# Moving the norm gain from the weights to the activations, with the first-pair schedule, Strassen operand buffers and weight-slot assignment reworked around it

A Trainium2 kernel in Tile, reviewed for correctness before it was run.

## The reference

~~~python
import jax, jax.numpy as jnp
from jax import lax
import numpy as np
D_MODEL = 1024
BATCH = 1
SEQ = 1024
DEPTH = 1
DEC_BATCH = 8
DEC_SEQ = 4
PAST_LEN = 8192
PAGE_SIZE = 128
D_MIX = D_MODEL
D_CONV = D_MIX // 2
CONV_HEADS = 8
D_POOL = D_MIX - D_CONV
POOL_WINDOWS = (2, 4, 8, 16)
N_POOL_GROUPS = len(POOL_WINDOWS)
POOL_GC = D_POOL // N_POOL_GROUPS
POOL_MAX = max(POOL_WINDOWS)
CONV_W = 3
D_IN = 4 * D_CONV + 2 * D_POOL
EPS = 1e-6
kernel_name = "hymba_conv_pool_decoder_step"
def _rmsnorm(x, g):
    xf = x.astype(jnp.float32)
    r = lax.rsqrt(jnp.mean(xf * xf, axis=-1, keepdims=True) + EPS)
    return (xf * r).astype(x.dtype) * g
def _mixer(h, conv_buf, pool_buf, n_past, w_in, conv_w, pool_w, pool_scale, w_out):
    bsz, s, _ = h.shape
    proj = jnp.einsum('bsd,de->bse', h, w_in)
    b_g, c_g, u, z_a, v, z_b = jnp.split(
        proj, [D_CONV, 2 * D_CONV, 3 * D_CONV, 4 * D_CONV, 4 * D_CONV + D_POOL], axis=-1)
    cu = c_g * u
    up = jnp.concatenate([conv_buf.astype(cu.dtype), cu], axis=1)
    yc = conv_w[0] * up[:, 0:s]
    for k in range(1, CONV_W):
        yc = yc + conv_w[k] * up[:, k:k + s]
    y_a = b_g * yc * jax.nn.silu(z_a)
    new_conv = up[:, -(CONV_W - 1):]
    vp = jnp.concatenate([pool_buf.astype(v.dtype), v], axis=1)
    vpf = vp.astype(jnp.float32)
    cs = jnp.concatenate([jnp.zeros((bsz, 1, D_POOL), jnp.float32),
                          jnp.cumsum(vpf, axis=1)], axis=1)
    cs_end = cs[:, POOL_MAX:POOL_MAX + s]
    pos = n_past + jnp.arange(s, dtype=jnp.int32) + 1
    means = []
    for gi, w in enumerate(POOL_WINDOWS):
        sl = slice(gi * POOL_GC, (gi + 1) * POOL_GC)
        wsum = cs_end[..., sl] - cs[:, POOL_MAX - w:POOL_MAX - w + s, sl]
        cnt = jnp.minimum(pos, w).astype(jnp.float32)[None, :, None]
        means.append(wsum / cnt)
    mean = jnp.concatenate(means, axis=-1)
    pooled = (mean - v.astype(jnp.float32)).astype(v.dtype)
    pooled = pooled.reshape(bsz, s, N_POOL_GROUPS, POOL_GC)
    pooled = jnp.einsum('bsgc,gcd->bsgd', pooled, pool_w).reshape(bsz, s, D_POOL)
    y_b = pooled * pool_scale * jax.nn.silu(z_b)
    new_pool = vp[:, -(POOL_MAX - 1):]
    y = jnp.einsum('bse,ed->bsd', jnp.concatenate([y_a, y_b], axis=-1), w_out)
    return y, new_conv, new_pool
def setup_inputs(seed: int = 0) -> dict:
    key = jax.random.key(seed)
    ks = jax.random.split(key, 12)
    f32 = jnp.float32
    x_prompt = jax.random.normal(ks[0], (BATCH, SEQ, D_MODEL), f32)
    x_sample = jax.random.normal(ks[1], (DEC_BATCH, DEC_SEQ, D_MODEL), f32)
    state_conv = jax.random.normal(ks[2], (DEPTH, DEC_BATCH, CONV_W - 1, D_CONV), f32)
    state_pool = jax.random.normal(ks[3], (DEPTH, DEC_BATCH, POOL_MAX - 1, D_POOL), f32)
    norm_g = 1.0 + 0.02 * jax.random.normal(ks[4], (DEPTH, D_MODEL), f32)
    w_in = jax.random.normal(ks[5], (DEPTH, D_MODEL, D_IN), f32) * D_MODEL ** -0.5
    conv_w = jax.random.normal(ks[6], (DEPTH, CONV_W, D_CONV), f32) * CONV_W ** -0.5
    pool_w = jax.random.normal(ks[7], (DEPTH, N_POOL_GROUPS, POOL_GC, POOL_GC), f32) * POOL_GC ** -0.5
    pool_scale = 1.0 + 0.02 * jax.random.normal(ks[8], (DEPTH, D_POOL), f32)
    w_out = jax.random.normal(ks[9], (DEPTH, D_MIX, D_MODEL), f32) * D_MIX ** -0.5
    final_g = 1.0 + 0.02 * jax.random.normal(ks[10], (D_MODEL,), f32)
    return {"x_prompt": x_prompt, "x_sample": x_sample,
            "state_conv": state_conv, "state_pool": state_pool,
            "norm_g": norm_g, "w_in": w_in, "conv_w": conv_w, "pool_w": pool_w,
            "pool_scale": pool_scale, "w_out": w_out, "final_g": final_g}
def reference(x_prompt, x_sample, state_conv, state_pool, norm_g, w_in, conv_w, pool_w,
              pool_scale, w_out, final_g):
    hp, hs = x_prompt, x_sample
    zero_conv = jnp.zeros((BATCH, CONV_W - 1, D_CONV), x_prompt.dtype)
    zero_pool = jnp.zeros((BATCH, POOL_MAX - 1, D_POOL), x_prompt.dtype)
    conv_p, pool_p, conv_s, pool_s = [], [], [], []
    for l in range(DEPTH):
        yp, ncp, npp = _mixer(_rmsnorm(hp, norm_g[l]), zero_conv, zero_pool, 0,
                              w_in[l], conv_w[l], pool_w[l], pool_scale[l], w_out[l])
        ys, ncs, nps = _mixer(_rmsnorm(hs, norm_g[l]), state_conv[l], state_pool[l], PAST_LEN,
                              w_in[l], conv_w[l], pool_w[l], pool_scale[l], w_out[l])
        hp = hp + yp
        hs = hs + ys
        conv_p.append(ncp); pool_p.append(npp); conv_s.append(ncs); pool_s.append(nps)
    y_prompt = _rmsnorm(hp, final_g)
    y_sample = _rmsnorm(hs, final_g)
    new_state_conv_p = jnp.stack(conv_p, axis=0)
    new_state_pool_p = jnp.stack(pool_p, axis=0)
    new_state_conv_s = jnp.stack(conv_s, axis=0)
    new_state_pool_s = jnp.stack(pool_s, axis=0)
    return (y_prompt, y_sample, new_state_conv_p, new_state_pool_p, new_state_conv_s, new_state_pool_s)
_drawn_inputs = setup_inputs
def setup_inputs(seed=0):
    import zlib
    import numpy as np
    out = dict(_drawn_inputs(seed))
    spreads = {}
    factors = {}
    for name, (base, spread) in spreads.items():
        noise = np.random.default_rng([zlib.crc32(name.encode()), seed]).standard_normal(out[name].shape)
        drawn = base * np.exp(spread * noise) if base else spread * noise
        out[name] = __import__('jax').numpy.asarray(drawn.astype(out[name].dtype))
    for name, factor in factors.items():
        out[name] = (out[name] * factor).astype(out[name].dtype)
    return out
~~~

## The kernel before

This version passed the check below.

~~~python
from contextlib import ExitStack
import concourse.bass as bass
import concourse.tile as tile
from concourse import mybir
from concourse._compat import with_exitstack
F32 = mybir.dt.float32
F32R = mybir.dt.float32r
AF = mybir.ActivationFunctionType
ALU = mybir.AluOpType
ET = mybir.EngineType
P = 128
D = 1024
KD = D // P
KH = KD // 2
SEQ = 1024
NB, NS = 8, 4
NSAMP = NB * NS
TOK = SEQ + NSAMP
NT = 3
TN = TOK // NT
NG = 4
NJ = 4
TAPS = 3
PM = 16
NWARM = 10
EPS = 1e-6
PAIRS = [(("v", 0), ("zb", 0)), (("c", 0), ("u", 0)), (("za", 0), ("b", 0)),
         (("v", 3), ("zb", 3)), (("c", 1), ("u", 1)), (("za", 1), ("b", 1)),
         (("v", 2), ("zb", 2)), (("c", 2), ("u", 2)), (("za", 2), ("b", 2)),
         (("v", 1), ("zb", 1)), (("c", 3), ("u", 3)), (("za", 3), ("b", 3))]
NP = len(PAIRS)
M_ORDER = [t for pair in PAIRS for t in pair]
NF = 2
M_BASE = {"b": 0, "c": 512, "u": 1024, "za": 1536, "v": 2048, "zb": 2560}
E_ORDER = [0, 4, 7, 1, 6, 2, 5, 3]
WF = NF * P + 1
NTT = 5
T0 = NTT * P
TC = TOK - T0
NTOK = (TOK + P - 1) // P
C_CW = 0
C_PS = C_CW + TAPS * NJ
C_CNT = C_PS + NG
C_FG = C_CNT + PM
C_ALL = C_FG + KD
@with_exitstack
def trunk(ctx, tc, xt, xres, xct, w_first, w_in, w_out, pool_w, par, fg, sconv, spool,
          yt, yc_out, nconv_p, npool_p, nconv_s, npool_s):
    nc = tc.nc
    cst = ctx.enter_context(tc.tile_pool(name="cst", bufs=1))
    xp = ctx.enter_context(tc.tile_pool(name="xp", bufs=1))
    wp = ctx.enter_context(tc.tile_pool(name="wp", bufs=1))
    tp = ctx.enter_context(tc.tile_pool(name="tp", bufs=9))
    sp = ctx.enter_context(tc.tile_pool(name="sp", bufs=3))
    sm = ctx.enter_context(tc.tile_pool(name="sm", bufs=2))
    ps = ctx.enter_context(tc.tile_pool(name="ps", bufs=8, space=bass.MemoryType.PSUM))
    cols = [slice(n * TN, (n + 1) * TN) for n in range(NT)]
    both = slice(0, 2 * TN)
    MUL, ADD = ALU.mult, ALU.add
    vt = nc.vector.tensor_tensor
    def tmp(name, dtype=F32):
        return tp.tile([P, TOK], dtype, tag="tmp", name=name)
    def snap(name):
        return sp.tile([P, TN], F32, tag="snap", name=name)
    def bank(name):
        return ps.tile([P, 512], F32, tag="ps", name=name)
    def xtile(tag, name):
        return xp.tile([P, 2, KH, TN], F32R, tag=tag, name=name)
    wz = nc.const_aps.tensor(1.0, [P, 512], mybir.dt.bfloat16)
    pw = bank("warm")
    for _ in range(NWARM):
        nc.tensor.matmul(pw, wz[:, 0:P], wz, start=True, stop=True)
    raw = {2: xp.tile([P, KD, TN], F32, tag="xa", name="raw_2"),
           1: xp.tile([P, KD, TN], F32, tag="xc", name="raw_1"),
           0: xp.tile([P, KD, TN], F32, tag="xd", name="raw_0")}
    wfraw = wp.tile([P, KD, WF], F32, tag="wraw", name="wfraw")
    def load_x(n, k, m):
        nc.sync.dma_start(raw[n][:, k:k + m, :], xt[:, n * KD + k:n * KD + k + m, :])
    for k, m in ((0, 1), (1, 1), (2, 1), (3, 1), (4, 2), (6, 2)):
        nc.sync.dma_start(wfraw[:, k:k + m, :], w_first[:, k:k + m, :])
        load_x(2, k, m)
    for n in (0, 1):
        for k in (0, 4):
            load_x(n, k, 4)
    wraw = {}
    def load_w(p):
        t = wp.tile([P, 4, KH * P], F32, tag="wraw", name=f"wraw_{p}")
        nc.sync.dma_start(t, w_in[:, 2 * p - 2:2 * p].rearrange("p t (h k) c -> p (t h) (k c)", h=2))
        wraw[p] = t
    eps = cst.tile([P, 1], F32, name="eps")
    nc.vector.memset(eps, EPS)
    warm = cst.tile([P, 1], F32, name="warm")
    nc.scalar.activation(warm[:, 0:1], eps, AF.Sqrt)
    ones = tmp("ones")[:, :P]
    nc.vector.memset(ones, 1.0)
    one = cst.tile([P, 1], F32, name="one")
    nc.vector.memset(one, 1.0)
    onesr = cst.tile([P, P], F32R, name="onesr")
    nc.vector.tensor_copy(onesr, ones)
    ident = sm.tile([P, 19 * NB], F32, tag="swin", name="ident")[:, :P]
    nc.gpsimd.memset(ident, 0.0)
    nc.gpsimd.affine_select(out=ident, in_=ident, compare_op=ALU.not_equal, fill=1.0, base=0,
                            pattern=[[-1, P]], channel_multiplier=1)
    ss = cst.tile([P, NTOK], F32, name="ss")
    nc.vector.memset(ss, 1.0)
    part = cst.tile([P, C_ALL], F32, name="part")
    scb = cst.tile([P, NJ, 6 * NB], F32, name="scb")
    spb = cst.tile([P, NG, 19 * NB], F32, name="spb")
    vb = cst.tile([P, PM + TOK], F32, name="vb")
    nc.vector.memset(vb[:, 0:PM], 0.0)
    up = cst.tile([P, 2 + TOK], F32, name="up")
    nc.vector.memset(up[:, 0:2], 0.0)
    ncp = cst.tile([P, NJ, 2], F32, name="ncp")
    npp = cst.tile([P, NG, PM - 1], F32, name="npp")
    R = cst.tile([P, TOK], F32, name="R")
    R2 = cst.tile([P, TOK], F32, name="R2")
    gain = cst.tile([P, KD], F32, name="gain")
    def split2(hi, lo, src):
        nc.scalar.activation(hi, src, AF.Copy)
        nc.vector.tensor_tensor(lo, src, hi.bitcast(F32), op=ALU.subtract)
    def split(dst, src):
        split2(dst[:, 0], dst[:, 1], src)
    A11, A12, A22 = xtile("xe", "A11"), xtile("xf", "A12"), xtile("xg", "A22")
    A21 = xtile("xb", "A21")
    pl = [xtile("xh", "pl_0"), xtile("xi", "pl_1")]
    blocks = {(0, 0): A11, (0, 1): A12, (1, 0): A21, (1, 1): A22, (2, 0): pl[0], (2, 1): pl[1]}
    def split_x(n, k, m):
        dst = blocks[n, k // KH]
        ks = slice(k % KH, k % KH + m)
        split2(dst[:, 0, ks], dst[:, 1, ks], raw[n][:, k:k + m])
    w0 = [wp.tile([P, 2, KH, 2 * P], F32R, tag="wt", bufs=5, name=f"w0_{h}") for h in range(2)]
    def prep_w0(k):
        t, q = w0[k // KH], k % KH
        src, g = wfraw[:, k, :2 * P], wfraw[:, k, 2 * P:]
        nc.scalar.activation(t[:, 0, q], src, AF.Copy, scale=g)
        nc.vector.scalar_tensor_tensor(t[:, 1, q], src, g, t[:, 0, q].bitcast(F32),
                                       op0=ALU.mult, op1=ALU.subtract)
    pm = {}
    def project_first(n, k):
        if k == 0:
            for i in range(2):
                pm[i, n] = bank(f"pm_{i}_{n}")[:, :TN]
        for s, (a, b) in enumerate(((0, 0), (1, 0), (0, 1))):
            for i in range(2):
                nc.tensor.matmul(pm[i, n], w0[k // KH][:, a, k % KH, i * P:(i + 1) * P],
                                 blocks[n, k // KH][:, b, k % KH],
                                 start=k == 0 and s == 0, stop=k == KD - 1 and s == 2)
    unit = {}
    tw = {}
    def gain_w(p):
        for k in range(KD):
            t = wraw[p][:, 0::2] if k < KH else wraw[p][:, 1::2]
            t = t[:, :, k % KH * P:(k % KH + 1) * P]
            nc.scalar.activation(t, t, AF.Copy, scale=gain[:, k:k + 1])
    def make_t(p):
        w = wraw[p]
        t = wp.tile([P, 4, KH * P], F32, tag="tw", name=f"tw_{p}")
        nc.vector.tensor_tensor(t[:, 0:2], w[:, 2:4], w[:, 0::2], op=ALU.subtract)
        nc.vector.tensor_tensor(t[:, 2], w[:, 3], t[:, 0], op=ALU.subtract)
        nc.vector.tensor_tensor(t[:, 3], w[:, 1], t[:, 2], op=ALU.subtract)
        tw[p] = t
    def make_unit(p, u):
        t = wp.tile([P, 2, 2, KH * P], F32R, tag="wt", bufs=5, name=f"w{u}_{p}")
        src = {"a": wraw, "b": wraw, "c": tw, "d": tw}[u][p][:, 0:2 if u in "ac" else 4][:, -2:]
        split(t, src)
        unit[p, u] = t
    WHERE = {"B21": ("a", 1), "B11": ("a", 0), "B12": ("b", 0), "B22": ("b", 1),
             "T1": ("c", 0), "T3": ("c", 1), "T2": ("d", 0), "T4": ("d", 1)}
    def block(pt, p, w, x, first, last):
        u, i = WHERE[w]
        t = unit[p, u]
        seq = [(k, a, b) for k in range(KH) for a, b in ((0, 1), (1, 0))]
        seq += [(k, 0, 0) for k in range(KH)]
        for s, (k, a, b) in enumerate(seq):
            nc.tensor.matmul(pt, t[:, a, i, k * P:(k + 1) * P], x[:, b, k],
                             start=first and s == 0, stop=last and s == len(seq) - 1,
                             skip_group_check=True)
    def load_rows(t, xk):
        nc.sync.dma_start(xk, xres[t * P:(t + 1) * P])
        return xk
    def square_rows(t, xk):
        nc.scalar.activation(xk, xk, AF.Square, accum_out=ss[:, t:t + 1])
    REST = 2 * TN - T0
    def squares_head(acc):
        sh = tmp("sq_h")[:, :KD * REST].rearrange("p (k c) -> p k c", k=KD)
        nc.scalar.activation(sh, raw[1][:, :, TN - REST:], AF.Square)
        return sh
    def sums_head(acc, sh):
        vt(sh[:, :4], sh[:, :4], sh[:, 4:], op=ADD)
        vt(sh[:, :2], sh[:, :2], sh[:, 2:4], op=ADD)
        vt(acc[:, :REST], sh[:, 0], sh[:, 1], op=ADD)
    def squares_last():
        sq = []
        for k in range(0, KD, 3):
            t = tmp(f"sq_{k}").rearrange("p (k c) -> p k c", c=TN)[:, :min(3, KD - k)]
            nc.scalar.activation(t, raw[2][:, k:min(k + 3, KD)], AF.Square)
            sq.append(t)
        return sq
    def sums_last(acc, sq):
        out = acc[:, REST:TC]
        vt(sq[0], sq[0], sq[1], op=ADD)
        vt(sq[0][:, :2], sq[0][:, :2], sq[2], op=ADD)
        yield
        vt(out, sq[0][:, 0], sq[0][:, 1], op=ADD)
        vt(out, out, sq[0][:, 2], op=ADD)
    def sums_rest(acc):
        pt = bank("rest")
        for t in range(NTT, NTOK):
            m = min(P, TOK - t * P)
            i = t - NTT
            nc.tensor.matmul(pt[:m, i:i + 1], acc[:, i * P:i * P + m], one, start=True, stop=True)
        nc.scalar.copy(ss[:, NTT:NTOK - 1], pt[:, :NTOK - 1 - NTT])
        nc.scalar.copy(ss[:NSAMP, NTOK - 1:], pt[:NSAMP, NTOK - 1 - NTT:NTOK - NTT])
    def rows():
        mru = sm.tile([P, 3, NTOK], F32, tag="mru", bufs=1, name="mru")
        ms, r, u = mru[:, 0], mru[:, 1], mru[:, 2]
        nc.vector.tensor_scalar(ms, ss, 1.0 / D, EPS, op0=ALU.mult, op1=ALU.add)
        nc.scalar.activation(u, ms, AF.Sqrt)
        nc.vector.reciprocal(r, u)
        nc.vector.tensor_tensor(u, ms, r, op=ALU.mult)
        nc.vector.tensor_tensor(u, u, r, op=ALU.mult)
        nc.vector.tensor_scalar(u, u, -0.5, 1.5, op0=ALU.mult, op1=ALU.add)
        nc.vector.tensor_tensor(r, r, u, op=ALU.mult)
        rh = sm.tile([P, NTOK], F32R, tag="rh", bufs=1, name="rh")
        nc.scalar.activation(rh, r, AF.Copy)
        vt(u, r, rh.bitcast(F32), op=ALU.subtract)
        dh, dl = (tp.tile([P, TOK], F32R, tag="tmp", name=f"diag_{a}") for a in range(2))
        for t in range(NTOK):
            m = min(P, TOK - t * P)
            nc.scalar.activation(dh[:, t * P:t * P + m], ident[:, :m], AF.Copy, scale=rh[:, t:t + 1].bitcast(F32))
            nc.vector.tensor_scalar(dl[:, t * P:t * P + m], ident[:, :m], u[:, t:t + 1], None, op0=ALU.mult)
        return dh, dl
    def rows_out(diag):
        for n in range(NT):
            pt = bank(f"pr_{n}")[:, :TN]
            for a in (1, 0):
                nc.tensor.matmul(pt, onesr, diag[a][:, cols[n]], start=a == 1, stop=a == 0)
            nc.scalar.copy(R[:, cols[n]], pt)
        nc.scalar.activation(R2, R, AF.Square)
    def sums_row(sums, name):
        w = sums.shape[1]
        pt = bank(f"pr_{name}")[:, :w]
        two = [tp.tile([P, TOK], F32R, tag="tmp", name=f"two_{a}_{name}")[:, :w] for a in range(2)]
        split2(two[0], two[1], sums)
        for a in (1, 0):
            nc.tensor.matmul(pt, onesr, two[a], start=a == 1, stop=a == 0)
        return pt
    def rows_rsqrt(out, pt, name):
        t = tp.tile([P, 512], F32, tag="tmp", name=f"rt_{name}")[:, :pt.shape[1]]
        nc.scalar.activation(t, pt, AF.Sqrt, scale=1.0 / D, bias=eps[:, 0:1])
        nc.vector.reciprocal(out, t)
        nc.vector.scalar_tensor_tensor(t, pt, D * EPS, out, op0=ALU.add, op1=ALU.mult)
        nc.vector.tensor_tensor(t, t, out, op=ALU.mult)
        nc.vector.tensor_scalar(t, t, -0.5 / D, 1.5, op0=ALU.mult, op1=ALU.add)
        nc.vector.tensor_tensor(out, out, t, op=ALU.mult)
    def silu(z):
        nc.scalar.activation(z, z, AF.Silu)
    done = []
    spill = []
    def finish_mix(m, name):
        done.append(m)
        if len(done) < KD:
            d = tc.dram_tile([P, TOK], F32, name=f"spill_{name}")
            nc.sync.dma_start(d, m)
            spill.append(d)
    pooled = {}
    szb = {}
    pws = cst.tile([P, 2, NG, P], F32R, name="pws")
    def after_v(g):
        w = 2 << g
        nc.scalar.copy(spb[:, g, 15 * NB:], vb[:, PM + SEQ:])
        nc.scalar.copy(npp[:, g, :], vb[:, PM + SEQ - 15:PM + SEQ])
        a, sa = vb, spb[:, g, :]
        bufs = [tmp(f"win_{g}_{z}") for z in range(min(g + 1, 2))]
        sbufs = [sm.tile([P, 19 * NB], F32, tag="swin", name=f"swin_{g}_{z}") for z in range(min(g + 1, 2))]
        st = 0
        for l in range(g + 1):
            s = 1 << l
            lo2 = 2 * s
            o, so = bufs[l % 2], sbufs[l % 2]
            nc.vector.tensor_tensor(o[:, lo2:PM + SEQ], a[:, lo2:PM + SEQ], a[:, lo2 - s:PM + SEQ - s], op=ALU.add)
            st += s
            nc.vector.tensor_tensor(so[:, st * NB:], sa[:, st * NB:], sa[:, (st - s) * NB:(19 - s) * NB], op=ALU.add)
            a, sa = o, so
        pt = tmp(f"pl_{g}")
        nc.vector.scalar_tensor_tensor(pt[:, 0:SEQ], a[:, PM:PM + SEQ], 1.0 / w, vb[:, PM:PM + SEQ],
                                       op0=ALU.mult, op1=ALU.subtract)
        nc.vector.scalar_tensor_tensor(pt[:, SEQ:], sa[:, 15 * NB:], 1.0 / w, spb[:, g, 15 * NB:],
                                       op0=ALU.mult, op1=ALU.subtract)
        e = w - 1
        ft = sm.tile([P, PM], F32, tag="first", bufs=1, name=f"first_{g}")
        nc.vector.tensor_tensor(ft[:, :e], a[:, PM:PM + e], part[:, C_CNT:C_CNT + e], op=ALU.mult)
        nc.vector.tensor_tensor(pt[:, 0:e], ft[:, :e], vb[:, PM:PM + e], op=ALU.subtract)
        two = [tmp(f"pooled_{g}_{a}", F32R) for a in range(2)]
        split2(two[0], two[1], pt)
        pooled[g] = two
    def pool_linear(g):
        m = tmp(f"yb_{g}")
        for n in range(NT):
            pt = bank(f"pp_{g}_{n}")
            for s, (a, b) in enumerate(((0, 1), (1, 0), (0, 0))):
                nc.tensor.matmul(pt[:, :TN], pws[:, a, g, :], pooled[g][b][:, cols[n]],
                                 start=(s == 0), stop=(s == 2))
            nc.vector.scalar_tensor_tensor(m[:, cols[n]], pt[:, :TN], part[:, C_PS + g:C_PS + g + 1],
                                           szb[g][:, cols[n]], op0=ALU.mult, op1=ALU.mult)
        finish_mix(m, f"b_{g}")
    keep = {}
    def after_u(j):
        nc.scalar.copy(scb[:, j, 2 * NB:], up[:, 2 + SEQ:])
        nc.scalar.copy(ncp[:, j, :], up[:, SEQ:SEQ + 2])
        yc = tmp(f"yc_{j}")
        cw = [part[:, C_CW + 4 * t + j:C_CW + 4 * t + j + 1] for t in range(TAPS)]
        nc.scalar.activation(yc[:, :SEQ], up[:, 0:SEQ], AF.Copy, scale=cw[0])
        nc.scalar.activation(yc[:, SEQ:], scb[:, j, 0:NSAMP], AF.Copy, scale=cw[0])
        for t in (1, 2):
            nc.vector.scalar_tensor_tensor(yc[:, :SEQ], up[:, t:t + SEQ], cw[t], yc[:, :SEQ],
                                           op0=ALU.mult, op1=ALU.add)
            nc.vector.scalar_tensor_tensor(yc[:, SEQ:], scb[:, j, t * NB:t * NB + NSAMP], cw[t],
                                           yc[:, SEQ:], op0=ALU.mult, op1=ALU.add)
        vt(yc, yc, R, op=MUL)
        keep["yc"] = yc
    def strassen(p, S1, S2, S3, S4, hooks):
        (q, j), (_, _) = PAIRS[p]
        if q == "v":
            left = vb[:, PM:]
            right = szb[j] = tmp(f"szb_{j}")
            scale = R
        elif q == "c":
            left, right = tmp(f"t_{j}"), tmp(f"um_{j}")
            scale = R2
        else:
            left, right = tmp(f"z_{j}"), tmp(f"y_{j}")
            scale = R
        n0, n1, n2 = cols
        def plain(i, name):
            pt = bank(name)[:, :TN]
            block(pt, p, ("B11", "B12")[i], pl[0], True, False)
            block(pt, p, ("B21", "B22")[i], pl[1], False, True)
            return pt
        a = bank(f"a_{p}")[:, :TN]
        s1 = snap(f"s1_{p}")
        block(a, p, "B11", A11, True, False)
        nc.scalar.copy(s1, a)
        b = bank(f"b_{p}")[:, :TN]
        block(b, p, "T2", S2, True, False)
        t1 = snap(f"t1_{p}")
        vt(t1, b, s1, op=ADD)
        c = bank(f"c_{p}")[:, :TN]
        block(c, p, "T1", S1, True, False)
        hooks.get("rest", lambda: None)()
        pL = plain(0, f"l_{p}")
        hooks.get("rows", lambda: None)()
        vt(left[:, n2], pL, scale[:, n2], op=MUL)
        block(a, p, "B21", A12, False, True)
        vt(left[:, n0], a, scale[:, n0], op=MUL)
        block(b, p, "T3", S3, False, False)
        t2 = snap(f"t2_{p}")
        vt(t2, b, s1, op=ADD)
        vt(right[:, n1], c, t2, op=ADD)
        hooks["early"]()
        pR = plain(1, f"r_{p}")
        if q == "v":
            vt(right[:, n2], pR, R[:, n2], op=MUL)
        elif q == "c":
            vt(up[:, 2 + 2 * TN:], pR, left[:, n2], op=MUL)
        else:
            nc.scalar.copy(right[:, n2], pR)
        hooks["middle"]()
        block(b, p, "T4", A22, False, True)
        vt(left[:, n1], b, s1, op=ADD)
        vt(left[:, n1], left[:, n1], scale[:, n1], op=MUL)
        block(c, p, "B22", S4, False, True)
        vt(right[:, n0], c, t1, op=ADD)
        hooks["late"]()
        if q == "v":
            after_v(j)
            vt(right[:, both], right[:, both], R[:, both], op=MUL)
            silu(right)
        elif q == "c":
            vt(up[:, 2:2 + 2 * TN], right[:, both], left[:, both], op=MUL)
            after_u(j)
        else:
            silu(left)
            vt(left, left, keep["yc"], op=MUL)
            vt(right, right, left, op=MUL)
            finish_mix(right, f"a_{j}")
    szb[0] = tmp("szb_0")
    heads = [vb[:, PM:], szb[0]]
    n0, n1, n2 = cols
    with tc.manual_schedule(engines={ET.PE, ET.Activation, ET.DVE, ET.Pool}):
        for k in range(KD):
            prep_w0(k)
            split_x(2, k, 1)
            project_first(2, k)
        nc.vector.tensor_copy(gain.rearrange("p (k o) -> p k o", o=1), wfraw[:, :, 2 * P:])
        load_w(1)
        nc.sync.dma_start(part, par)
        xk = [load_rows(t, q[:, :D]) for t, q in enumerate((R, R2, up[:, 2:]))]
        acc = tmp("acc")
        for n in (0, 1):
            for k in range(0, KD, 2):
                split_x(n, k, 2)
            for k in range(KD):
                project_first(n, k)
        sh = squares_head(acc)
        S1f, S3f, S2f = raw[1][:, KH:], raw[1][:, :KH], raw[0][:, :KH]
        vt(S1f, raw[1][:, :KH], raw[1][:, KH:], op=ADD)
        vt(S3f, raw[0][:, :KH], raw[1][:, :KH], op=ALU.subtract)
        gain_w(1)
        make_unit(1, "a")
        for i in range(2):
            nc.scalar.copy(heads[i][:, n2], pm[i, 2])
        sq = squares_last()
        vt(S2f, S1f, raw[0][:, :KH], op=ALU.subtract)
        make_t(1)
        make_unit(1, "b")
        load_w(2)
        S4f = [tp.tile([P, 2, TN], F32, tag="tmp", name=f"S4f_{h}") for h in range(2)]
        for h in range(2):
            vt(S4f[h], raw[0][:, KH + 2 * h:KH + 2 * h + 2], S2f[:, 2 * h:2 * h + 2], op=ALU.subtract)
        S1 = xtile("xa", "S1")
        split(S1, S1f)
        make_unit(1, "c")
        S3 = xtile("xb", "S3")
        split(S3, S3f)
        x34 = wp.tile([P, 2, D], F32, tag="wt", bufs=5, name="x34")
        xk += [load_rows(t, x34[:, t - 3]) for t in (3, 4)]
        for t in range(3):
            square_rows(t, xk[t])
        for n in (0, 1):
            for i in range(2):
                nc.scalar.copy(heads[i][:, cols[n]], pm[i, n])
        t_0, um = tmp("t_0"), tmp("um_0")
        def plain1(i):
            pt = bank(f"lr{i}_1")[:, :TN]
            block(pt, 1, ("B11", "B12")[i], pl[0], True, False)
            block(pt, 1, ("B21", "B22")[i], pl[1], False, True)
            return pt
        pL = plain1(0)
        pa, pb, pc = (bank(f"{q}_1")[:, :TN] for q in "abc")
        s1, t1, t2 = (snap(f"{q}_1") for q in ("s1", "t1", "t2"))
        block(pa, 1, "B11", A11, True, False)
        nc.scalar.copy(s1, pa)
        pR = plain1(1)
        block(pa, 1, "B21", A12, False, True)
        S2 = xtile("xc", "S2")
        split(S2, S2f)
        make_unit(1, "d")
        S4 = xtile("xd", "S4")
        for h in range(2):
            ks = slice(2 * h, 2 * h + 2)
            split2(S4[:, 0, ks], S4[:, 1, ks], S4f[h])
        nc.scalar.copy(t_0[:, n2], pL)
        block(pb, 1, "T2", S2, True, False)
        vt(t1, pb, s1, op=ADD)
        block(pc, 1, "T1", S1, True, False)
        sums = sums_last(acc, sq)
        gain_w(2)
        make_unit(2, "a")
        nc.scalar.copy(t_0[:, n0], pa)
        next(sums)
        block(pb, 1, "T3", S3, False, False)
        vt(t2, pb, s1, op=ADD)
        vt(um[:, n1], pc, t2, op=ADD)
        make_t(2)
        for t in (3, 4):
            square_rows(t, xk[t])
        vt(up[:, 2 + 2 * TN:], pR, t_0[:, n2], op=MUL)
        make_unit(2, "d")
        block(pb, 1, "T4", A22, False, True)
        vt(t_0[:, n1], pb, s1, op=ADD)
        block(pc, 1, "B22", S4, False, True)
        vt(um[:, n0], pc, t1, op=ADD)
        make_unit(2, "c")
        sums_head(acc, sh)
        for _ in sums:
            pass
        make_unit(2, "b")
        vt(up[:, 2:2 + 2 * TN], um[:, both], t_0[:, both], op=MUL)
    diag = []
    nc.sync.dma_start(scb[:, :, 0:2 * NB], sconv)
    nc.sync.dma_start(spb[:, :, 0:15 * NB], spool)
    def scale_heads():
        vt(up[:, 2:], up[:, 2:], R2, op=MUL)
        after_u(0)
        vt(vb[:, PM:], vb[:, PM:], R, op=MUL)
        vt(szb[0], szb[0], R, op=MUL)
        silu(szb[0])
        pwraw = tmp("pwraw")[:, :NG * P].rearrange("p (g c) -> p g c", c=P)
        nc.sync.dma_start(pwraw, pool_w)
        split(pws, pwraw)
        after_v(0)
    def rest():
        sums_rest(acc)
        diag.extend(rows())
    def rows_2():
        rows_out(diag)
    def pair(p):
        nxt = p + 1 < NP
        def early():
            if nxt:
                load_w(p + 1)
                gain_w(p + 1)
                make_t(p + 1)
                make_unit(p + 1, "a")
        def middle():
            if nxt:
                make_unit(p + 1, "d")
                make_unit(p + 1, "c")
        def late():
            if nxt:
                make_unit(p + 1, "b")
            if p == 2:
                scale_heads()
        hooks = {"early": early, "middle": middle, "late": late}
        if p == 2:
            hooks.update(rest=rest, rows=rows_2)
        strassen(p, S1, S2, S3, S4, hooks)
        if p == 3:
            pool_linear(0)
        if PAIRS[p - 1][0][0] == "v":
            pool_linear(PAIRS[p - 1][0][1])
    with tc.manual_schedule(engines={ET.PE}):
        for p in range(2, NP):
            pair(p)
    nc.sync.dma_start(npool_p, npp)
    nc.sync.dma_start(npool_s, spb[:, :, 4 * NB:])
    nc.sync.dma_start(nconv_p, ncp)
    nc.sync.dma_start(nconv_s, scb[:, :, 4 * NB:])
    wo, mix = {}, {}
    fgt = vb[:, :D]
    nc.sync.dma_start(fgt, fg.partition_broadcast(P))
    WO_TAG = [(wp, "wraw", 1), (wp, "tw", 1), (wp, "wt", 5), (wp, "wt", 5), (wp, "wt", 5),
              (wp, "wt", 5), (wp, "wt", 5), (xp, "xd", 1)]
    MIX_TAG = ["xe", "xc", "xa", "xf", "xb", "xh", "xi", "xg"]
    for k in range(KD):
        pool, tag, bufs = WO_TAG[k]
        wr = tp.tile([P, D], F32, tag="tmp", name=f"woraw_{k}")
        nc.sync.dma_start(wr, w_out[:, k])
        wo[k] = pool.tile([P, 2, D], F32R, tag=tag, bufs=bufs, name=f"wo_{k}")
        split(wo[k], wr)
        if k < KD - 1:
            mr = tmp(f"mixraw_{k}")
            nc.sync.dma_start(mr, spill[k])
        else:
            mr = done[k]
        mix[k] = xp.tile([P, 2, TOK], F32R, tag=MIX_TAG[k], name=f"mix_{k}")
        split(mix[k], mr)
    PASSES = ((1, 0), (0, 1), (0, 0))
    zt = {}
    def load_zt(t):
        zt[t] = tp.tile([P, D], F32, tag="tmp", name=f"zt_{t}")
        nc.sync.dma_start(zt[t], xres[t * P:(t + 1) * P])
    def pieces(t):
        cut = (0, 512, 768, 1024) if t == NTT - 1 else (0, 512, 1024)
        return [(slice(a, b), bank(f"po_{t}_{a}")[:, :b - a]) for a, b in zip(cut, cut[1:])]
    def out_mm(c, pt, t, k):
        for s, (a, b) in enumerate(PASSES):
            nc.tensor.matmul(pt, mix[k][:, b, t * P:(t + 1) * P], wo[k][:, a, c],
                             start=(k == 0 and s == 0), stop=(k == KD - 1 and s == 2))
    def out_tail(t, pcs):
        z = zt[t]
        last = t == NTT - 1
        ss = sm.tile([P, 3], F32, tag="ss", name=f"ss_{t}")
        for i, (c, pt) in enumerate(pcs):
            nc.vector.tensor_tensor(z[:, c], pt, z[:, c], op=ALU.add)
            nc.scalar.activation(pt, z[:, c], AF.Square, accum_out=ss[:, i:i + 1])
        rest = sm.tile([P, 2], F32, tag="rest", name=f"rest_{t}")
        if len(pcs) == 3:
            nc.vector.tensor_tensor(rest[:, 1:2], ss[:, 0:1], ss[:, 1:2], op=ALU.add)
        head = rest[:, 1:2] if len(pcs) == 3 else ss[:, 0:1]
        nc.vector.tensor_scalar(rest[:, 0:1], head, 1.0 / D, EPS, op0=ALU.mult, op1=ALU.add)
        nc.vector.tensor_scalar(rest[:, 1:2], rest[:, 0:1], -0.5, None, op0=ALU.mult)
        if last:
            for c, _ in pcs[:-1]:
                nc.vector.tensor_tensor(z[:, c], z[:, c], fgt[:, c], op=ALU.mult)
            G, H = 384, pcs[-1][0].start
            zg = tp.tile([P, D - H], F32, tag="tmp", name="zg")
            nc.gpsimd.tensor_tensor(zg, z[:, H:], fgt[:, H:], op=ALU.mult)
        i = len(pcs) - 1
        four = sm.tile([P, 4], F32, tag="four", name=f"four_{t}")
        s1, h, r, u = (four[:, q:q + 1] for q in range(4))
        nc.scalar.activation(s1, ss[:, i:i + 1], AF.Sqrt, scale=1.0 / D, bias=rest[:, 0:1])
        nc.vector.scalar_tensor_tensor(h, ss[:, i:i + 1], -0.5 / D, rest[:, 1:2], op0=ALU.mult, op1=ALU.add)
        nc.vector.reciprocal(r, s1)
        nc.vector.tensor_scalar(u, r, r[:, 0:1], h[:, 0:1], op0=ALU.mult, op1=ALU.mult)
        nc.vector.scalar_tensor_tensor(r, u, 1.5, r, op0=ALU.add, op1=ALU.mult)
        rows = slice(t * P, (t + 1) * P)
        if last:
            nc.vector.tensor_scalar(z[:, :G], z[:, :G], r[:, 0:1], None, op0=ALU.mult)
            nc.scalar.activation(z[:, G:H], z[:, G:H], AF.Copy, scale=r[:, 0:1])
            nc.vector.tensor_scalar(z[:, H:], zg, r[:, 0:1], None, op0=ALU.mult)
            nc.sync.dma_start(yt[rows, :G], z[:, :G])
            nc.scalar.dma_start(yt[rows, G:], z[:, G:])
        else:
            nc.vector.scalar_tensor_tensor(z, z, r[:, 0:1], fgt, op0=ALU.mult, op1=ALU.mult)
            nc.sync.dma_start(yt[rows], z)
    zc = {}
    def load_zc(d):
        t = tp.tile([P, 2, TC], F32, tag="tmp", name=f"zc_{d}")
        nc.sync.dma_start(t, xct[:, d:d + 2, :])
        for q in range(2):
            zc[d + q] = t[:, q, :]
        zc[d, 2] = t
    first = [0, 1, 2]
    for t in first:
        load_zt(t)
    pcs = {t: pieces(t) for t in first}
    for k in range(KD):
        for t in first:
            for c, pt in pcs[t]:
                out_mm(c, pt, t, k)
    for t in first:
        out_tail(t, pcs[t])
    for d in range(0, KD, 2):
        load_zc(d)
    accc = R2[:, :TC]
    for d in range(KD):
        pt = bank(f"pc_{d}")[:, :TC]
        for k in range(KD):
            for s, (a, b) in enumerate(PASSES):
                nc.tensor.matmul(pt, wo[k][:, a, d * P:(d + 1) * P], mix[k][:, b, T0:],
                                 start=(k == 0 and s == 0), stop=(k == KD - 1 and s == 2))
        nc.vector.tensor_tensor(zc[d], pt, zc[d], op=ALU.add)
        if d == 0:
            nc.scalar.activation(accc, zc[d], AF.Square)
        else:
            nc.scalar.activation(pt, zc[d], AF.Square)
            nc.vector.tensor_tensor(accc, pt, accc, op=ALU.add)
    def chan_tail():
        rc = R[:, :TC]
        rows_rsqrt(rc, sums_row(accc, "c"), "c")
        for d0, m in ((0, 2), (2, 2), (4, 2), (6, 2)):
            for d in range(d0, d0 + m):
                nc.vector.scalar_tensor_tensor(zc[d], zc[d], part[:, C_FG + d:C_FG + d + 1], rc,
                                               op0=ALU.mult, op1=ALU.mult)
            nc.sync.dma_start(yc_out[:, d0:d0 + m, :], zc[d0, m])
    for t in range(len(first), NTT):
        load_zt(t)
    for t in range(len(first), NTT):
        p2 = pieces(t)
        for i, (c, pt) in enumerate(p2):
            for k in range(KD):
                out_mm(c, pt, t, k)
            if t == len(first) and i == 0:
                chan_tail()
        out_tail(t, p2)
_INS = [
    ("xt", (P, NT * KD, TN)), ("xres", (T0, D)), ("xct", (P, KD, TC)), ("w_first", (P, KD, WF)),
    ("w_in", (P, len(M_ORDER) - NF, KD, P)),
    ("w_out", (P, KD, D)), ("pool_w", (P, NG, P)), ("par", (P, C_ALL)), ("fg", (D,)),
    ("sconv", (P, NJ, 2 * NB)), ("spool", (P, NG, 15 * NB)),
]
_OUTS = [
    ("yt", (T0, D)), ("yc", (P, KD, TC)), ("nconv_p", (P, NJ, 2)), ("npool_p", (P, NG, PM - 1)),
    ("nconv_s", (P, NJ, 2 * NB)), ("npool_s", (P, NG, 15 * NB)),
]
def _lay_out(x_prompt, x_sample, state_conv, state_pool, norm_g, w_in, conv_w, pool_w,
             pool_scale, w_out, final_g):
    import numpy as np
    f = lambda a: np.asarray(a, dtype=np.float32)
    x = np.concatenate([f(x_prompt)[0], f(x_sample).transpose(1, 0, 2).reshape(NSAMP, D)], axis=0)
    xt = x.reshape(NT, TN, KD, P).transpose(3, 0, 2, 1).reshape(P, NT * KD, TN)
    xct = x[T0:].reshape(TC, KD, P).transpose(2, 1, 0)
    w = f(w_in)[0]
    wi = np.stack([
        w[:, M_BASE[q] + i * P:M_BASE[q] + (i + 1) * P].reshape(KD, P, P).transpose(1, 0, 2)
        for q, i in M_ORDER], axis=1)
    wf = np.concatenate([wi[:, :NF].transpose(0, 2, 1, 3).reshape(P, KD, NF * P),
                         f(norm_g)[0].reshape(KD, P).T[:, :, None]], axis=2)
    wo = f(w_out)[0].reshape(KD, P, D)[E_ORDER].transpose(1, 0, 2)
    par = np.concatenate([
        f(conv_w)[0].reshape(TAPS * NJ, P).T,
        f(pool_scale)[0].reshape(NG, P).T,
        np.broadcast_to((1.0 / np.arange(1, PM + 1)).astype(np.float32), (P, PM)),
        f(final_g).reshape(KD, P).T,
    ], axis=1)
    sc = f(state_conv)[0].reshape(NB, 2, NJ, P).transpose(3, 2, 1, 0).reshape(P, NJ, 2 * NB)
    sp = f(state_pool)[0].reshape(NB, 15, NG, P).transpose(3, 2, 1, 0).reshape(P, NG, 15 * NB)
    arrays = dict(xt=xt, xres=x[:T0], xct=xct, w_first=wf, w_in=wi[:, NF:], w_out=wo,
                  pool_w=f(pool_w)[0].transpose(1, 0, 2), par=par, fg=f(final_g), sconv=sc, spool=sp)
    return {f"in_{n}_dram": np.ascontiguousarray(arrays[n]) for n, _ in _INS}
def _give_back(r):
    import numpy as np
    yt, yc, ncp, npp, ncs, nps = (np.asarray(r[f"out_{n}_dram"]) for n, _ in _OUTS)
    c = np.ascontiguousarray
    y = np.concatenate([yt, yc.transpose(2, 1, 0).reshape(TC, D)], axis=0)
    return (
        c(y[:SEQ].reshape(1, SEQ, D)),
        c(y[SEQ:].reshape(NS, NB, D).transpose(1, 0, 2)),
        c(ncp.transpose(2, 1, 0).reshape(1, 1, 2, NJ * P)),
        c(npp.transpose(2, 1, 0).reshape(1, 1, 15, NG * P)),
        c(ncs.reshape(P, NJ, 2, NB).transpose(3, 2, 1, 0).reshape(1, NB, 2, NJ * P)),
        c(nps.reshape(P, NG, 15, NB).transpose(3, 2, 1, 0).reshape(1, NB, 15, NG * P)),
    )
def kernel(**inputs):
    import concourse.bacc as _bacc
    from concourse.bass_utils import run_bass_kernel_spmd as _run
    arrays = _lay_out(**inputs)
    nc = _bacc.Bacc("TRN2", target_bir_lowering=False, num_devices=1, dynamic_dma_scratch_size=1024)
    args = [nc.dram_tensor(f"in_{n}_dram", s, F32, kind="ExternalInput").ap() for n, s in _INS]
    args += [nc.dram_tensor(f"out_{n}_dram", s, F32, kind="ExternalOutput").ap() for n, s in _OUTS]
    with tile.TileContext(nc) as tc:
        trunk(tc, *args)
    r = _run(nc, [arrays], core_ids=[0])
    return _give_back(r.results[0])
~~~

## The change

The change applies `norm_g` once to the activations as they are split into float32r halves, so the eight ACT passes per pair in `gain_w` disappear. The Strassen sums S1 to S4 are rebuilt with the gain folded in, for S1, S2 and S4 by `scalar_tensor_tensor` operations; S1 to S3 are formed in place over the raw x tiles. Input tiles 2 and 0 are streamed together so that the first projection has more early work. The rotating five-slot `wt` tag becomes five named one-slot tags, with an explicit map of which unit reuses which slot.

~~~diff
--- before.py
+++ after.py
@@ -55,9 +55,10 @@
     sm = ctx.enter_context(tc.tile_pool(name="sm", bufs=2))
     ps = ctx.enter_context(tc.tile_pool(name="ps", bufs=8, space=bass.MemoryType.PSUM))
     cols = [slice(n * TN, (n + 1) * TN) for n in range(NT)]
     both = slice(0, 2 * TN)
-    MUL, ADD = ALU.mult, ALU.add
+    MUL, ADD, SUB = ALU.mult, ALU.add, ALU.subtract
+    n0, n1, n2 = cols
     vt = nc.vector.tensor_tensor
     def tmp(name, dtype=F32):
         return tp.tile([P, TOK], dtype, tag="tmp", name=name)
     def snap(name):
@@ -75,14 +76,15 @@
            0: xp.tile([P, KD, TN], F32, tag="xd", name="raw_0")}
     wfraw = wp.tile([P, KD, WF], F32, tag="wraw", name="wfraw")
     def load_x(n, k, m):
         nc.sync.dma_start(raw[n][:, k:k + m, :], xt[:, n * KD + k:n * KD + k + m, :])
-    for k, m in ((0, 1), (1, 1), (2, 1), (3, 1), (4, 2), (6, 2)):
+    GROUPS = ((0, 1), (1, 2), (3, 2), (5, 3))
+    for k, m in GROUPS:
         nc.sync.dma_start(wfraw[:, k:k + m, :], w_first[:, k:k + m, :])
-        load_x(2, k, m)
-    for n in (0, 1):
-        for k in (0, 4):
-            load_x(n, k, 4)
+        for n in (2, 0):
+            load_x(n, k, m)
+    for k in (0, 4):
+        load_x(1, k, 4)
     wraw = {}
     def load_w(p):
         t = wp.tile([P, 4, KH * P], F32, tag="wraw", name=f"wraw_{p}")
         nc.sync.dma_start(t, w_in[:, 2 * p - 2:2 * p].rearrange("p t (h k) c -> p (t h) (k c)", h=2))
@@ -123,19 +125,22 @@
     A11, A12, A22 = xtile("xe", "A11"), xtile("xf", "A12"), xtile("xg", "A22")
     A21 = xtile("xb", "A21")
     pl = [xtile("xh", "pl_0"), xtile("xi", "pl_1")]
     blocks = {(0, 0): A11, (0, 1): A12, (1, 0): A21, (1, 1): A22, (2, 0): pl[0], (2, 1): pl[1]}
-    def split_x(n, k, m):
-        dst = blocks[n, k // KH]
-        ks = slice(k % KH, k % KH + m)
-        split2(dst[:, 0, ks], dst[:, 1, ks], raw[n][:, k:k + m])
-    w0 = [wp.tile([P, 2, KH, 2 * P], F32R, tag="wt", bufs=5, name=f"w0_{h}") for h in range(2)]
-    def prep_w0(k):
-        t, q = w0[k // KH], k % KH
-        src, g = wfraw[:, k, :2 * P], wfraw[:, k, 2 * P:]
-        nc.scalar.activation(t[:, 0, q], src, AF.Copy, scale=g)
-        nc.vector.scalar_tensor_tensor(t[:, 1, q], src, g, t[:, 0, q].bitcast(F32),
-                                       op0=ALU.mult, op1=ALU.subtract)
+    def split_x(n, k, g):
+        dst, src = blocks[n, k // KH], raw[n][:, k]
+        hi, lo = (dst[:, a, k % KH] for a in range(2))
+        nc.scalar.activation(hi, src, AF.Copy, scale=g)
+        nc.vector.scalar_tensor_tensor(lo, src, g, hi.bitcast(F32), op0=MUL, op1=SUB)
+    def wtile(i, shape, name, dtype=F32R):
+        return wp.tile(shape, dtype, tag=f"wt{i}", name=name)
+    w0 = [wtile(h, [P, 2, KH, 2 * P], f"w0_{h}") for h in range(2)]
+    def prep_w0(k0, m):
+        for h in range(2):
+            a, b = max(k0, h * KH), min(k0 + m, (h + 1) * KH)
+            if a < b:
+                q = slice(a - h * KH, b - h * KH)
+                split2(w0[h][:, 0, q], w0[h][:, 1, q], wfraw[:, a:b, :2 * P])
     pm = {}
     def project_first(n, k):
         if k == 0:
             for i in range(2):
@@ -145,23 +150,25 @@
                 nc.tensor.matmul(pm[i, n], w0[k // KH][:, a, k % KH, i * P:(i + 1) * P],
                                  blocks[n, k // KH][:, b, k % KH],
                                  start=k == 0 and s == 0, stop=k == KD - 1 and s == 2)
     unit = {}
+    slot = {}
     tw = {}
-    def gain_w(p):
-        for k in range(KD):
-            t = wraw[p][:, 0::2] if k < KH else wraw[p][:, 1::2]
-            t = t[:, :, k % KH * P:(k % KH + 1) * P]
-            nc.scalar.activation(t, t, AF.Copy, scale=gain[:, k:k + 1])
-    def make_t(p):
+    def make_t(p, steps=(0, 1)):
         w = wraw[p]
-        t = wp.tile([P, 4, KH * P], F32, tag="tw", name=f"tw_{p}")
-        nc.vector.tensor_tensor(t[:, 0:2], w[:, 2:4], w[:, 0::2], op=ALU.subtract)
-        nc.vector.tensor_tensor(t[:, 2], w[:, 3], t[:, 0], op=ALU.subtract)
-        nc.vector.tensor_tensor(t[:, 3], w[:, 1], t[:, 2], op=ALU.subtract)
-        tw[p] = t
+        if 0 in steps:
+            tw[p] = wp.tile([P, 4, KH * P], F32, tag="tw", name=f"tw_{p}")
+        t = tw[p]
+        if 0 in steps:
+            vt(t[:, 0:2], w[:, 2:4], w[:, 0::2], op=SUB)
+        if 1 in steps:
+            vt(t[:, 2], w[:, 3], t[:, 0], op=SUB)
+            vt(t[:, 3], w[:, 1], t[:, 2], op=SUB)
     def make_unit(p, u):
-        t = wp.tile([P, 2, 2, KH * P], F32R, tag="wt", bufs=5, name=f"w{u}_{p}")
+        if p not in slot:
+            q = slot[p - 1]
+            slot[p] = {"a": q["spare"], "d": q["a"], "c": q["c"], "b": q["d"], "spare": q["b"]}
+        t = wtile(slot[p][u], [P, 2, 2, KH * P], f"w{u}_{p}")
         src = {"a": wraw, "b": wraw, "c": tw, "d": tw}[u][p][:, 0:2 if u in "ac" else 4][:, -2:]
         split(t, src)
         unit[p, u] = t
     WHERE = {"B21": ("a", 1), "B11": ("a", 0), "B12": ("b", 0), "B22": ("b", 1),
@@ -330,9 +337,8 @@
             scale = R2
         else:
             left, right = tmp(f"z_{j}"), tmp(f"y_{j}")
             scale = R
-        n0, n1, n2 = cols
         def plain(i, name):
             pt = bank(name)[:, :TN]
             block(pt, p, ("B11", "B12")[i], pl[0], True, False)
             block(pt, p, ("B21", "B22")[i], pl[1], False, True)
@@ -385,52 +391,52 @@
             vt(right, right, left, op=MUL)
             finish_mix(right, f"a_{j}")
     szb[0] = tmp("szb_0")
     heads = [vb[:, PM:], szb[0]]
-    n0, n1, n2 = cols
     with tc.manual_schedule(engines={ET.PE, ET.Activation, ET.DVE, ET.Pool}):
-        for k in range(KD):
-            prep_w0(k)
-            split_x(2, k, 1)
-            project_first(2, k)
+        for k0, m in GROUPS:
+            prep_w0(k0, m)
+            for k in range(k0, k0 + m):
+                for n in (2, 0):
+                    split_x(n, k, wfraw[:, k, 2 * P:])
+                    project_first(n, k)
         nc.vector.tensor_copy(gain.rearrange("p (k o) -> p k o", o=1), wfraw[:, :, 2 * P:])
+        gk = [gain[:, k:k + 1] for k in range(KD)]
         load_w(1)
         nc.sync.dma_start(part, par)
         xk = [load_rows(t, q[:, :D]) for t, q in enumerate((R, R2, up[:, 2:]))]
+        slot[1] = {"a": 2, "b": 3, "d": 4, "c": 0}
+        slot[2] = {"a": 1, "d": 2, "c": 0, "b": 4, "spare": 3}
         acc = tmp("acc")
-        for n in (0, 1):
-            for k in range(0, KD, 2):
-                split_x(n, k, 2)
-            for k in range(KD):
-                project_first(n, k)
+        for k in range(KD):
+            split_x(1, k, gk[k])
+            project_first(1, k)
         sh = squares_head(acc)
-        S1f, S3f, S2f = raw[1][:, KH:], raw[1][:, :KH], raw[0][:, :KH]
-        vt(S1f, raw[1][:, :KH], raw[1][:, KH:], op=ADD)
-        vt(S3f, raw[0][:, :KH], raw[1][:, :KH], op=ALU.subtract)
-        gain_w(1)
+        S3f, S2f, S1f = raw[1][:, :KH], raw[1][:, KH:], raw[0][:, :KH]
+        vt(S3f, raw[0][:, :KH], raw[1][:, :KH], op=SUB)
         make_unit(1, "a")
+        for k in range(KH):
+            nc.scalar.activation(S3f[:, k], S3f[:, k], AF.Copy, scale=gk[k])
+        for k in range(KH):
+            nc.vector.scalar_tensor_tensor(S2f[:, k], S2f[:, k], gk[KH + k], S3f[:, k], op0=MUL, op1=SUB)
+        make_t(1)
+        make_unit(1, "b")
         for i in range(2):
             nc.scalar.copy(heads[i][:, n2], pm[i, 2])
         sq = squares_last()
-        vt(S2f, S1f, raw[0][:, :KH], op=ALU.subtract)
-        make_t(1)
-        make_unit(1, "b")
-        load_w(2)
-        S4f = [tp.tile([P, 2, TN], F32, tag="tmp", name=f"S4f_{h}") for h in range(2)]
-        for h in range(2):
-            vt(S4f[h], raw[0][:, KH + 2 * h:KH + 2 * h + 2], S2f[:, 2 * h:2 * h + 2], op=ALU.subtract)
-        S1 = xtile("xa", "S1")
-        split(S1, S1f)
-        make_unit(1, "c")
+        make_unit(1, "d")
+        S2 = xtile("xa", "S2")
+        split(S2, S2f)
         S3 = xtile("xb", "S3")
         split(S3, S3f)
-        x34 = wp.tile([P, 2, D], F32, tag="wt", bufs=5, name="x34")
+        make_unit(1, "c")
+        x34 = wtile(1, [P, 2, D], "x34", F32)
         xk += [load_rows(t, x34[:, t - 3]) for t in (3, 4)]
-        for t in range(3):
+        load_w(2)
+        for k in range(KH):
+            nc.vector.scalar_tensor_tensor(S1f[:, k], S1f[:, k], gk[k], S2f[:, k], op0=MUL, op1=ADD)
+        for t in (3, 4):
             square_rows(t, xk[t])
-        for n in (0, 1):
-            for i in range(2):
-                nc.scalar.copy(heads[i][:, cols[n]], pm[i, n])
         t_0, um = tmp("t_0"), tmp("um_0")
         def plain1(i):
             pt = bank(f"lr{i}_1")[:, :TN]
             block(pt, 1, ("B11", "B12")[i], pl[0], True, False)
@@ -442,41 +448,46 @@
         block(pa, 1, "B11", A11, True, False)
         nc.scalar.copy(s1, pa)
         pR = plain1(1)
         block(pa, 1, "B21", A12, False, True)
-        S2 = xtile("xc", "S2")
-        split(S2, S2f)
-        make_unit(1, "d")
+        S1 = xtile("xc", "S1")
+        split(S1, S1f)
+        S4f = [tp.tile([P, 2, TN], F32, tag="tmp", name=f"S4f_{h}") for h in range(2)]
+        for k in range(KH):
+            nc.vector.scalar_tensor_tensor(S4f[k // 2][:, k % 2], raw[0][:, KH + k], gk[KH + k], S2f[:, k],
+                                           op0=MUL, op1=SUB)
+        make_unit(2, "a")
+        for n in (0, 1):
+            for i in range(2):
+                nc.scalar.copy(heads[i][:, cols[n]], pm[i, n])
+        block(pb, 1, "T2", S2, True, False)
+        vt(t1, pb, s1, op=ADD)
         S4 = xtile("xd", "S4")
         for h in range(2):
             ks = slice(2 * h, 2 * h + 2)
             split2(S4[:, 0, ks], S4[:, 1, ks], S4f[h])
+        block(pc, 1, "T1", S1, True, False)
         nc.scalar.copy(t_0[:, n2], pL)
-        block(pb, 1, "T2", S2, True, False)
-        vt(t1, pb, s1, op=ADD)
-        block(pc, 1, "T1", S1, True, False)
-        sums = sums_last(acc, sq)
-        gain_w(2)
-        make_unit(2, "a")
+        make_t(2, (0,))
         nc.scalar.copy(t_0[:, n0], pa)
-        next(sums)
         block(pb, 1, "T3", S3, False, False)
         vt(t2, pb, s1, op=ADD)
         vt(um[:, n1], pc, t2, op=ADD)
-        make_t(2)
-        for t in (3, 4):
+        make_t(2, (1,))
+        make_unit(2, "d")
+        for t in range(2):
             square_rows(t, xk[t])
-        vt(up[:, 2 + 2 * TN:], pR, t_0[:, n2], op=MUL)
-        make_unit(2, "d")
         block(pb, 1, "T4", A22, False, True)
         vt(t_0[:, n1], pb, s1, op=ADD)
+        make_unit(2, "c")
         block(pc, 1, "B22", S4, False, True)
         vt(um[:, n0], pc, t1, op=ADD)
-        make_unit(2, "c")
+        square_rows(2, xk[2])
+        for _ in sums_last(acc, sq):
+            pass
         sums_head(acc, sh)
-        for _ in sums:
-            pass
         make_unit(2, "b")
+        vt(up[:, 2 + 2 * TN:], pR, t_0[:, n2], op=MUL)
         vt(up[:, 2:2 + 2 * TN], um[:, both], t_0[:, both], op=MUL)
     diag = []
     nc.sync.dma_start(scb[:, :, 0:2 * NB], sconv)
     nc.sync.dma_start(spb[:, :, 0:15 * NB], spool)
@@ -499,9 +510,8 @@
         nxt = p + 1 < NP
         def early():
             if nxt:
                 load_w(p + 1)
-                gain_w(p + 1)
                 make_t(p + 1)
                 make_unit(p + 1, "a")
         def middle():
             if nxt:
@@ -529,16 +539,16 @@
     nc.sync.dma_start(nconv_s, scb[:, :, 4 * NB:])
     wo, mix = {}, {}
     fgt = vb[:, :D]
     nc.sync.dma_start(fgt, fg.partition_broadcast(P))
-    WO_TAG = [(wp, "wraw", 1), (wp, "tw", 1), (wp, "wt", 5), (wp, "wt", 5), (wp, "wt", 5),
-              (wp, "wt", 5), (wp, "wt", 5), (xp, "xd", 1)]
+    WO_TAG = [(wp, "wraw"), (wp, "tw")]
+    WO_TAG += [(wp, f"wt{slot[NP - 1][u]}") for u in ("spare", "a", "c", "d", "b")] + [(xp, "xd")]
     MIX_TAG = ["xe", "xc", "xa", "xf", "xb", "xh", "xi", "xg"]
     for k in range(KD):
-        pool, tag, bufs = WO_TAG[k]
+        pool, tag = WO_TAG[k]
         wr = tp.tile([P, D], F32, tag="tmp", name=f"woraw_{k}")
         nc.sync.dma_start(wr, w_out[:, k])
-        wo[k] = pool.tile([P, 2, D], F32R, tag=tag, bufs=bufs, name=f"wo_{k}")
+        wo[k] = pool.tile([P, 2, D], F32R, tag=tag, name=f"wo_{k}")
         split(wo[k], wr)
         if k < KD - 1:
             mr = tmp(f"mixraw_{k}")
             nc.sync.dma_start(mr, spill[k])
~~~

## The check

The check is the build for the chip, then a run in the instruction-level simulator with its race detector on. The run must end, and the outputs must be finite and agree with the reference within bounds. The ways it can end:

A. it passes
B. a data race: two accesses to the same memory (SBUF, PSUM or DRAM) that nothing orders, a PSUM bank conflict among them
C. a semaphore race: a wait that different increments can meet, or an increment or clear that is not ordered with a wait and can change what the wait sees
D. deadlock or hang: instructions wait on each other for ever, whether the build finds the cycle, the simulator stops, or the run times out
E. NaN or inf turns up in an output or on the way
F. wrong values: finite, but they differ from the reference by more than the check allows
G. a read of memory that was never written or still holds another tile's data, or an access out of bounds
H. the build refuses the kernel: no space, an operand or instruction that the hardware rules do not allow, or a check of the builder such as low-precision accumulation
I. the chip stops the program with an error

## The review, before the run

**Algebra.** `S3f` is (x11 − x21), then scaled by `gk[k]`. `S2f` becomes g·x22 − S3, which is A21 + A22 − A11. `S1f` becomes g·x11 + S2, which is A21 + A22. S4 is g·x12 − S2. All four match the old definitions. `squares_head` reads `raw[1]` before the in-place work and `squares_last` reads the unscaled `raw[2]`, so the norm sums are right.

**First loads.** `GROUPS` covers 1+2+2+3 = 8 chunks. Group (3,2) is cut correctly across `w0[0]` and `w0[1]`. `gain` is copied from `wfraw` before `load_w(1)` takes the `wraw` slot. Safe.

**Weight slots.**
- `wc_1` takes wt0 after `w0_0`, and `x34` takes wt1 after `w0_1`.
- `wa_2` takes wt1 after `square_rows` of rows 3 and 4, which is earlier on ACT.
- `wd_2` takes wt2 after `block(pa, 1, "B21", …)`; `wc_2` takes wt0 after T3; `wb_2` takes wt4 after T4.
- From pair 3 the recurrence a←spare, d←a, c←c, b←d, spare←b repeats this order.
- Every reuse follows the last PE reader. Space is still 5 × 8 KiB. `WO_TAG` at the end names the five slots in their order of release.

**PSUM.** Warm, six `pm` banks and `lr0_1` make eight. `pa` takes the warm bank. `lr1_1` and `pb` take the two `pm[i, 2]` banks. `pc` is first written after the copies of the other heads. Safe.

**tmp.** `szb_0`, `sq_h`, three `sq`, two `S4f`, `t_0` and `um` make nine. `acc` is the tenth, first written in `sums_last`, after the S4 split has freed `S4f`. Safe.

**In-place row loads.** `square_rows(2, xk[2])` is traced before either write of `up`. Safe.

**x slots.** This is the doubtful place. Tags of `xp` have one slot each: `raw_2` is xa, `raw_1` is xc, `raw_0` is xd.
- `S2 = xtile("xa", "S2")` needs `raw_2`, whose last reader is `squares_last`, earlier. Safe.
- `S3` in xb needs A21, last read by `project_first(1, 3)`. Safe.
- `S4` in xd needs `raw_0`, read by `split(S1, S1f)` and the `S4f` loop, both earlier in the code.
- `S1 = xtile("xc", "S1")` needs `raw_1` released. The change sets `S3f, S2f, S1f = raw[1][:, :KH], raw[1][:, KH:], raw[0][:, :KH]`, so `S2f` lives in `raw_1`.

After `split(S1, S1f)`, the code still runs four operations `scalar_tensor_tensor(S4f[k // 2][:, k % 2], raw[0][:, KH + k], gk[KH + k], S2f[:, k], …)`. These read `raw_1`.

A slot is released only after every accessor of its tile. The first write of S1 is the ACT copy in `split2`, and it waits for those four DVE reads. On DVE the order is fixed by `tc.manual_schedule(engines={ET.PE, ET.Activation, ET.DVE, ET.Pool})`. The DVE half of `split(S1, S1f)` comes ahead of the `S4f` loop and needs the ACT half.

The cycle is: ACT S1 hi → release of `raw_1` → DVE `S4f` → DVE S1 lo → ACT S1 hi. Nothing outside the listed engines can break it.

The old version had no such cycle. Its `S2f` lay in `raw_0`, and `S4f` was computed before any of these x tiles was allocated. The xc slot was taken only after `split(S1, S1f)` and `split(S3, S3f)`, the last readers of `raw_1`.

If the slot were handed over regardless, S4 would be computed from overwritten bytes, giving G or F. Tile's release rule makes the wait cycle the first outcome, and it should be found at build.

**Numerics.** x·g is split into hi and lo the same way the weights were before. No concern.

The least trusted lines are `S1 = xtile("xc", "S1")` and the `S4f` loop after it.

Chances: A 7%, B 1%, C 1%, D 84%, E 1%, F 2%, G 2%, H 2%, I 0%.

Forecast: D

## The result

The version deadlocked.

~~~text
DeadlockException: Deadlock detected!
Tile wraw_3_765 (needed by I-766, InstDMACopy from kernel.py::90) is waiting for a slot of tag 'wraw' of pool 'wp' (bufs=1); all of that tag's slots are held by wraw_2_406.
Tile S1_497 (needed by I-498, InstActivation from kernel.py::121) is waiting for a slot of tag 'xc' of pool 'xp' (bufs=1); all of that tag's slots are held by raw_1_88.
If the tiles on a line above must be live at the same time, raise bufs= for their tag or give some of them another tag.
  line 713, in kernel: with tile.TileContext(nc) as tc:
~~~

## The repair

A later version passed the same check. Against the failing version:

~~~diff
--- before.py
+++ after.py
@@ -434,9 +434,9 @@
         load_w(2)
         for k in range(KH):
             nc.vector.scalar_tensor_tensor(S1f[:, k], S1f[:, k], gk[k], S2f[:, k], op0=MUL, op1=ADD)
-        for t in (3, 4):
+        for t in (3, 4, 2):
             square_rows(t, xk[t])
-        t_0, um = tmp("t_0"), tmp("um_0")
+        t_0, um = tmp("t_0"), up[:, 2:]
         def plain1(i):
             pt = bank(f"lr{i}_1")[:, :TN]
             block(pt, 1, ("B11", "B12")[i], pl[0], True, False)
@@ -449,12 +449,12 @@
         nc.scalar.copy(s1, pa)
         pR = plain1(1)
         block(pa, 1, "B21", A12, False, True)
-        S1 = xtile("xc", "S1")
-        split(S1, S1f)
         S4f = [tp.tile([P, 2, TN], F32, tag="tmp", name=f"S4f_{h}") for h in range(2)]
         for k in range(KH):
             nc.vector.scalar_tensor_tensor(S4f[k // 2][:, k % 2], raw[0][:, KH + k], gk[KH + k], S2f[:, k],
                                            op0=MUL, op1=SUB)
+        S1 = xtile("xc", "S1")
+        split(S1, S1f)
         make_unit(2, "a")
         for n in (0, 1):
             for i in range(2):
@@ -481,7 +481,6 @@
         make_unit(2, "c")
         block(pc, 1, "B22", S4, False, True)
         vt(um[:, n0], pc, t1, op=ADD)
-        square_rows(2, xk[2])
         for _ in sums_last(acc, sq):
             pass
         sums_head(acc, sh)
~~~

## Which parts matter

Each of these was run through the same check:

- only the part of the repair at lines 437 to 439 (from `for t in (3, 4):`) of the failing version: deadlocked, as before
- only the part of the repair at lines 458 to 458 (from `make_unit(2, "a")`) of the failing version: deadlocked, as before
- only the part of the repair at lines 484 to 484 (from `square_rows(2, xk[2])`) of the failing version: deadlocked, as before
- the repair without its part at lines 437 to 439 (from `for t in (3, 4):`) of the failing version: gave wrong values ("output 0 (1, 1024, 1024): relative error 4.190e-01 (under 2e-2 is asked for); farthest at (0, 272, 696): 2.0970115661621094 for -3.1264617443084717 / output 1 (8, 4, 1024): relative error 4.550e-07 (under 2e-2 is asked for); farthest at (3, 3, 410): 1.1308579444885254 for 1.1308557987213135 / output 2 (1, 1, 2, 512): relative error 6.018e-07 (under 2e-2 is asked for); farthest at (0, 0, 0, 72): 3.519348621368408 for 3.5193519592285156")
- the repair without its part at lines 452 to 453 (from `S1 = xtile("xc", "S1")`) of the failing version: deadlocked, as before
- the repair without its part at lines 484 to 484 (from `square_rows(2, xk[2])`) of the failing version: gave wrong values ("output 0 (1, 1024, 1024): relative error 2.630e-01 (under 2e-2 is asked for); farthest at (0, 16, 224): -2.8080475330352783 for 1.1510480642318726 / output 1 (8, 4, 1024): relative error 4.550e-07 (under 2e-2 is asked for); farthest at (3, 3, 410): 1.1308579444885254 for 1.1308557987213135 / output 2 (1, 1, 2, 512): relative error 6.018e-07 (under 2e-2 is asked for); farthest at (0, 0, 0, 72): 3.519348621368408 for 3.5193519592285156")

## Why

**The fault.** The change moves the Strassen sums `S1f` and `S2f` to other raw tiles: `S3f, S2f, S1f = raw[1][:, :KH], raw[1][:, KH:], raw[0][:, :KH]`. `S2f` now lies in `raw_1`, the tile that holds the only slot of tag `xc`.

In code order the holder comes first: `raw_1` is filled by the input loads. The waiter comes later, with `S1 = xtile("xc", "S1")` and `split(S1, S1f)`. After those two lines stands the `S4f` loop, whose operations read `S2f[:, k]`, and so read `raw_1`.

Tile frees a slot only when every accessor of its tile is done. The block is under `tc.manual_schedule(engines={ET.PE, ET.Activation, ET.DVE, ET.Pool})`, so DVE keeps its code order. The chain is:

1. The ACT copy in `split2` that first writes S1 waits for the `xc` slot, that is, for the release of `raw_1`.
2. That release waits for the `S4f` operations on DVE.
3. On DVE these stand behind the subtraction of `split(S1, S1f)`.
4. That subtraction reads `hi`, which the copy of step 1 must write.

The message states step 1: S1, needed by an `InstActivation`, waits for `xc`, held by `raw_1_88`.

**The other line of the message.** `wraw_2` is filled by `load_w(2)`, before S1 in the code. Its readers, such as `make_unit(2, "a")` and `make_t(2, (0,))`, stand behind the stuck S1 split on ACT and DVE. `wraw_3` comes later still, from `load_w(p + 1)` in the `early` hook of the pair with `p == 2`. It is a consequence, not a second fault.

**What cures it.** The repair deletes the two S1 lines at 452 to 453 and puts them after the `S4f` loop, at 458. Then every reader of `raw_1` precedes the first write of S1. `S1f` in `raw_0` is still read before S4 takes `xd`. This removes the cycle itself; it does not hide it from the checker.

The runs agree:
- The insertion at 458 alone leaves the early S1 in place and deadlocks.
- The repair without the deletion at 452 to 453 deadlocks.
- The repair without 437 to 439 ends, though with wrong values. Moving S1 therefore breaks the deadlock while `um` is still a `tmp` tile.

**What has nothing to do with it.** The parts at 437 to 439 and at 484 each deadlock alone. They belong together: they square row tile 2 earlier and let `um` live in `up[:, 2:]`. With S1 moved, half of that pair gives wrong values.

- Without 437 to 439, row tile 2 is never squared. `ss[:, 2]` keeps the 1.0 of its memset, so tokens 256 to 383 get a wrong norm. The farthest error, at token 272, lies there.
- Without the deletion at 484, the second `square_rows(2, xk[2])` squares in place bytes that now hold `um`, and writes `ss[:, 2]` again. Tokens 0 to 703 take `up` from `um`, and the farthest error is at token 16. `vt(up[:, 2 + 2 * TN:], pR, t_0[:, n2], op=MUL)` writes the later tokens from `pR` afterwards, which fits the samples and the conv state coming out right.

**Not settled.** Moving S1 with 437 to 439 and 484 left as in the failing version was not run. By the code it should pass, since `square_rows(2, xk[2])` then precedes both `vt` writes into `up`. The runs do not show what the `um` change gains.

## On a chip

The build refuses the kernel, so nothing reaches a chip. Were the same order and waits emitted, the chip would hang: the Trainium skill's page "TensorE: Matmul & The Clock Gate" gives ACT and DVE strict FIFO queues, and its page "Debugging Trainium Hangs" lists an unsatisfiable set of waits as a cause of hangs. That, and the outcome if the slot were handed over early (S4 computed from overwritten `S2f`), is not run.

## The review in hindsight

The review was right in letter and cause. The deciding step was to list, for each one-slot `xp` tag that the block takes again, the tile in possession and its last reader. That showed `S2f` lying in `raw_1`, with four reads of it traced after `split(S1, S1f)`. It then used the manual DVE order to close the loop: "ACT S1 hi → release of `raw_1` → DVE `S4f` → DVE S1 lo → ACT S1 hi". The message names the same waiter, holder and tag.

It also explained why the old version had no such cycle, which the code bears out: `S2f` lay in `raw_0`, and `S4f` was computed earlier.

Its clearance of the `tmp` count fits the runs: the repair without 437 to 439, with `um` still a `tmp` tile, built and ran to its end. That run has no `square_rows(2, xk[2])`, so its clearance of the in-place row loads rests on the code alone. The review did not mention the `wraw` wait, but that wait only follows from the one it named.

## What to carry to other kernels

When scratch views are moved to other tiles, list again for every one-slot tag the last reader of the tile in possession, views included, and check that it precedes the first write of the next tile in code order. Under a fixed engine order, a later reader of the old tile that stands behind an instruction needing the new one is a deadlock. In a deadlock message with several lines, place each waiter and holder in code order; a later one may only be stuck behind the first. When a buffer is given to a second use, check that its earlier reader stands before the first write of that use, and move it where it does not: here, with S1 moved, leaving the late `square_rows(2, xk[2])` in place behind the writes of `um` gave wrong values, and so did deleting it without squaring row tile 2 earlier.
